# A change to a kernel

A Trainium2 kernel in raw Bass. Each change is traced through the code before it is run; then its result is given, and at the end why.

## The inputs

From the reference program:

~~~python
D_MODEL = 1024
BATCH = 1
SEQ = 256
DEPTH = 2
SSD_HEADS = 16
SSD_HEAD_DIM = 64
D_SSD = SSD_HEADS * SSD_HEAD_DIM
SSD_GROUPS = 2
SSD_STATE = 128
SSD_CONV = 4
SSD_CHUNK = 256
CONV_DIM = D_SSD + 2 * SSD_GROUPS * SSD_STATE
ATT_HEADS = 8
ATT_HEAD_DIM = 128
D_ATT = ATT_HEADS * ATT_HEAD_DIM
IDX_HEADS = 8
IDX_HEAD_DIM = 64
TOPK_MAX = 256
Q_BLOCK = 128
ROPE_THETA = 500000.0
ATT_ROPE_DIM = ATT_HEAD_DIM // 4
IDX_ROPE_DIM = IDX_HEAD_DIM // 4
D_MIX = D_SSD + D_ATT
D_FF = 2816
EPS = 1e-6
MIX_SPLITS = (D_SSD, CONV_DIM, SSD_HEADS, D_ATT, D_ATT, D_ATT,
              IDX_HEADS * IDX_HEAD_DIM, IDX_HEAD_DIM, IDX_HEADS)
SPLIT_POINTS = tuple(int(p) for p in np.cumsum(MIX_SPLITS)[:-1])
D_IN_PROJ = sum(MIX_SPLITS)
GRID_W = 64
CTX_LEN = 256
HEAD_DIM = 64
CONV_W = 512
CONV_K = 31
NA_HEADS = 8
NA_W = NA_HEADS * HEAD_DIM
NA_KH_MAX = 8
NA_KW = 16
NA_QCW = 16
NA_KCW = 32
NA_NCB = GRID_W // NA_QCW
GQA_Q_HEADS = 8
GQA_KV_HEADS = 2
N_BRANCH = 3
NEG = -1e30
def setup_inputs(seed=0):
    out = dict(first_inputs(seed))
    for name, value in second_inputs(seed + 1).items():
        if name != "x":
            out[name + "_2"] = value
    return out
def setup_inputs(seed=0):
    import zlib
    import numpy as np
    out = dict(_drawn_inputs(seed))
    spreads = {}
    factors = {'ssd_norm': 2.9,
     'norm_ffn2': 4.273,
     'final_norm': 2.768,
     'b_mod_2': 4.257,
     'norm1_g_2': 6.229,
     'norm2_g_2': 2.67,
     'conv_b_2': 8.0,
     'conv_ln_g_2': 6.093,
     'conv_ln_b_2': 8.0,
     'na_rpb_2': 8.0,
     'q_norm_g_2': 8.0,
     'k_norm_g_2': 8.0}
    for name, (base, spread) in spreads.items():
        noise = np.random.default_rng([zlib.crc32(name.encode()), seed]).standard_normal(out[name].shape)
        drawn = base * np.exp(spread * noise) if base else spread * noise
        out[name] = jnp.asarray(drawn.astype(out[name].dtype))
    for name, factor in factors.items():
        out[name] = (out[name] * factor).astype(out[name].dtype)
    return out
~~~

## The kernel

This version passes the check below. Parts that the changes do not touch are left out, as marked.

~~~python
from contextlib import ExitStack
import concourse.bass as bass
from concourse import mybir
F32 = mybir.dt.float32
F32R = mybir.dt.float32r
I32 = mybir.dt.int32
ALU = mybir.AluOpType
ACT = mybir.ActivationFunctionType
AX = mybir.AxisListType
P = 128
D = 1024
T = 256
KD = D // P
DEPTH = 2
FF = 2816
# ... lines 16 to 19 left out
SSD_H, SSD_P = 16, 64
# ... lines 21 to 23 left out
ATT_H = 8
TOPK = 64
COL_Z, COL_XBC, COL_DT, COL_QKV, COL_QI, COL_KI = 0, 1024, 2560, 2576, 5648, 6160
N_KW = 72
# ... lines 28 to 35 left out
GRID = 64
# ... lines 37 to 39 left out
NW = 6
SLOT = 2048
PC = 256
# ... lines 43 to 45 left out
NUP = 3
MIX_ORDER = [("xbc", 6), ("dt", 1), ("kw", 1), ("qidx", 2), ("z", 4), ("qkv", 12)]
# ... lines 48 to 56 stand in the diff
TP1 = 6.28125
TP2 = 0.0019350051879882812
TP3 = TWO_PI - TP1 - TP2
ROUND = 12582912.0
class At:
    def __init__(self, const=0, terms=()):
        self.const, self.terms = const, tuple(terms)
# ... lines 64 to 67 left out
    def times(self, m):
        return At(self.const * m, [(r, c * m) for r, c in self.terms])
    def over(self, m):
        assert all(c % m == 0 for _, c in self.terms)
        return At(self.const // m, [(r, c // m) for r, c in self.terms])
    @property
    def val(self):
        v = self.const
# ... lines 76 to 81 stand in the diff
        nonlocal item
        nonlocal thirds
        for i in range(FF_IN_PIECES):
            out.append((name + "_in", i, item + i))
        item += FF_IN_PIECES
        for i in range(FF_OUT_PIECES):
            out.append((name + "_out", i, item + i // 3 if i % 3 == 2 else ("third", thirds + i // 3 * 2 + i % 3)))
# ... lines 89 to 101 stand in the diff
    ff("ffn2")
    return out, item
LAYER1, ITEMS1 = layer_pieces()
PIECES1 = len(LAYER1)
# ... lines 106 to 121 stand in the diff
DVE_START, DVE_CHAIN1, POOL_CHAIN1 = 18, 93, 20
def halves_of(layer):
# ... lines 124 to 127 left out
def layer2_pieces(item, layer):
    out = []
    for name, n in PROJ2:
        for i in range(n):
            out.append((name, i, item + (i | 1 if name == "glu" else i)))
        item += n
    for br in BRANCH2:
        for i in range(4):
            out.append(("gate_" + br, i, item))
            item += 1
        for i in range(2):
            out.append(("branch_" + br, i, item + 1))
# ... lines 140 to 152 left out
PARAMS = {}
def param_rows():
    at = 0
# ... lines 156 to 164 left out
def program(nc, g, out):
    with ExitStack() as ctx:
        address = {}
        def sb(name, cols, dt=F32):
            address[name] = -(-nc.sbuf_base // 32) * 32
            return ctx.enter_context(nc.sbuf_tensor(name, [P, cols], dt))
        def sem(name):
            return ctx.enter_context(nc.semaphore(name))
        ring = sb("ring", NW * SLOT)
        xT = sb("xT", 2 * KD * T)[:, :].rearrange("p (h c t) -> p h c t", h=2, c=KD)
        hT_flat = sb("hT", 2 * KD * T)
        hT = hT_flat[:, :].rearrange("p (h c t) -> p h c t", h=2, c=KD)
        sq_flat = sb("sq", 2 * KD * T)
        sq = sq_flat[:, :].rearrange("p (h c t) -> p h c t", h=2, c=KD)
        R = sb("R", 12288)
        Q = sb("Q", 6144)
        G = sb("G", 3584)
        A2 = sb("A2", 2048)
        gkT = sb("gkT", 512)
        bias_na = sb("bias_na", 2 * T)[:, :].rearrange("p (b j) -> p b j", b=2)
        params = sb("params", PARAM_TILES * P)
        modraw = sb("modraw", DEPTH * 96)
        ident = sb("ident", P)
        ones = sb("ones", P)
        tri = sb("tri", 2 * T)[:, :].rearrange("p (s l) -> p s l", s=2)
        caus = sb("caus", 2 * T)[:, :].rearrange("p (s l) -> p s l", s=2)
        namask = sb("namask", T)
        gain_qk = sb("gain_qk", DEPTH * 2 * HD)[:, :].rearrange("p (l k d) -> p l k d", l=DEPTH, k=2)
# ... lines 193 to 199 stand in the diff
            return G[:, 0:KD * T].rearrange("p (h c t) -> p h c t", h=1, c=KD)
        slots = [ring[:, i * SLOT:(i + 1) * SLOT] for i in range(NW)]
# ... lines 202 to 208 left out
        hid_up, hid_low = [over(name, "R", i * KF * T, KF * T).rearrange("p (c t) -> p c t", c=KF)
                           for i, name in enumerate(("hid_up", "hid_low"))]
# ... lines 211 to 217 stand in the diff
        IW = 648
        idxt = R[:, 9264:9264 + 2 * IW].rearrange("p (s n) -> p s n", s=2)
        qiT = R[:, 10560:10560 + 1024].rearrange("p (c t) -> p c t", c=4)
        kiT = R[:, 11584:11584 + T]
        qkv = Q[:, :].rearrange("p (s n) -> p s n", s=2)
        qT = sq_flat[:, 0:2048].rearrange("p (h t) -> p h t", h=ATT_H)
        kT = sq_flat[:, 2048:4096].rearrange("p (h t) -> p h t", h=ATT_H)
# ... lines 225 to 232 left out
        def sm(i, kind):
            third = G[:, 2048:2560] if kind == "b1" else sq_flat[:, 0:512]
# ... lines 235 to 242 left out
        cin = R[:, 4096:4096 + KC2 * cin_pitch].rearrange("p (c t) -> p c t", c=KC2)
        cout = R[:, 8192:10240].rearrange("p (c t) -> p c t", c=KC2)
        naoT = R[:, 8192:10240].rearrange("p (c t) -> p c t", c=KC2)
        goT = R[:, 10240:12288].rearrange("p (c t) -> p c t", c=KC2)
        lnsq = R[:, 10240:12288].rearrange("p (c t) -> p c t", c=KC2)
# ... lines 248 to 257 left out
        angle = Q[:, 3072:3072 + 256].rearrange("p (i s f) -> p i s f", i=8, s=2)
        rp_raw = Q[:, 4096:4096 + 2 * RPB_C].rearrange("p (s c) -> p s c", s=2)
# ... lines 260 to 266 stand in the diff
        top8 = take(16).rearrange("p (s k) -> p s k", s=2)
        wi = take(16).rearrange("p (s k) -> p s k", s=2)
        dcol = take(16)
        mx, nmx, rsum, rinv = [take(6).rearrange("p (b s) -> p b s", b=3) for _ in range(4)]
# ... lines 271 to 277 stand in the diff
        cos2 = trig2[:, 0:64].rearrange("p (s r f) -> p s r f", s=2, r=2)
        sin2 = trig2[:, 64:128].rearrange("p (s r f) -> p s r f", s=2, r=2)
        freq_row = angle[:, 7, 0, :]
        root = pT[1]
        psum = [ctx.enter_context(nc.psum_tensor(f"bank{i}", [P, 512], F32)) for i in range(8)]
        pair = [(psum[0], psum[1]), (psum[2], psum[3])]
        M = psum[4:8]
        rpb_scratch = nc.dram_tensor("rpb_scratch", (DEPTH * 8 * RPB_R, PADC), F32, kind="Internal").ap()
        def pcol(name, i=0, layer=None, per=0):
            at = PARAMS[name][0] + i
            if layer is None:
                return params[:, at:at + 1]
            v = layer.times(per) + at
            return params[:, bass.ds(v.val, 1)] if v.terms else params[:, v.const:v.const + 1]
        landed = [sem(f"weights_landed{i}") for i in range(NW)]
        gemm_filled = sem("gemm_filled")
        pair_free = [sem("pair_free0"), sem("pair_free1")]
        ident_landed, consts_landed = sem("ident_landed"), sem("consts_landed")
# ... lines 296 to 302 stand in the diff
        sq_ready, ssq_filled, root_ready = sem("sq_ready"), sem("ssq_filled"), sem("root_ready")
# ... lines 304 to 361 left out
        mod = modraw[:, :].rearrange("p (l c v) -> p l c v", l=DEPTH, v=2)
# ... lines 363 to 395 left out
        def woven_before(layer, i, kind):
            what, b, n, part, parts = woven(layer).get(i - 1, (None, 0, 0, 0, 0))
            return (b, n) if what == kind and part == parts - 1 else None
        def filled(eng, item):
            eng.wait_ge(gemm_filled, (item + (FILLED_START + 1)).val)
        def evicted(eng, item):
            eng.wait_ge(pair_free[item.const % 2], (item.over(2) + 2).val)
        def all_evicted(eng, end):
            evicted(eng, end + (-1))
            evicted(eng, end + (-2))
        def piece_of(pos):
            return slots[pos.const % NW], landed[pos.const % NW]
        def apart(eng):
            eng.sem_inc(waits_apart, 1)
# ... lines 410 to 426 left out
        def _(sp):
            def load(pos, src, k, cols, before):
                slot, landed_here = piece_of(pos)
# ... lines 430 to 434 left out
                sp.dma_start(slot[:, 0:k * cols].rearrange("p (k n) -> p k n", k=k), src).then_inc(landed_here, 16)
            def rows(w, l):
                at = w[bass.ds(l.val, 1)] if l.terms else w[l.const:l.const + 1]
                return at.rearrange("a (k p) n -> p (a k) n", p=P)
            def layer1_source(name, i, l):
                if name in ("ffn1_in", "ffn2_in"):
                    w = rows(g["w_" + name], l)
                    at = (i // 2) * PC + (i % 2) * FF
# ... lines 443 to 454 left out
                at, n = {"xbc": (COL_XBC, PC), "dt": (COL_DT, SSD_H), "kw": (COL_KI, N_KW), "qidx": (COL_QI, PC),
# ... lines 456 to 489 left out
            for layer in range(DEPTH):
# ... lines 491 to 493 left out
                for name, i, end in pieces:
                    ends[pos] = ("third", At(end[1])) if isinstance(end, tuple) else At(end)
                    before = ends[pos - NW]
                    if name == "ffn_in":
                        at = (i // 2) * PC + (i % 2) * FF
# ... lines 499 to 515 left out
                    else:
                        at = {"glu": C2_A + (CONV2 if i % 2 == 0 else 0) + (i // 2) * PC - i * PC,
# ... lines 518 to 528 left out
        def _(pool):
# ... lines 530 to 541 left out
            def rotate(x1, x2, cos, sin, tmp, chain, ready):
# ... lines 543 to 546 left out
                chain(pool.tensor_tensor(x1, tmp[0], tmp[1], ALU.subtract))
                return pool.tensor_tensor(x2, tmp[2], tmp[3], ALU.add).then_inc(ready, 1)
# ... lines 549 to 555 stand in the diff
                all_evicted(pool, mix + 10)
                for s in range(2):
# ... lines 558 to 560 left out
                    rotate(v[:, :, 0:8], v[:, :, 8:16], cs_, sn_, tmp, chain, roped_idx)
                    pool.wait_ge(roped_idx, (l.times(4) + (2 * s + 1)).val)
# ... lines 563 to 569 stand in the diff
                    v = qkv[:, s, 0:2048].rearrange("p (h d) -> p h d", h=16)
                    cs_, sn_ = [t[:, s, :].unsqueeze(1).broadcast_to([P, 16, 16]) for t in (cos1, sin1)]
                    rotate(v[:, :, 0:16], v[:, :, 16:32], cs_, sn_, [rope1[:, n] for n in range(4)], chain, roped_qk)
                assert chain.n == POOL_CHAIN1, chain.n
            filled(pool, At((DEPTH - 1) * ITEMS1 + FF2_ITEM))
            pool.dma_start(ctx_stage, g["ctx_2"].rearrange("a (s p) n -> p (a s) n", p=P)).then_inc(ctx_landed, 16)
            chain = Chain(pool, pool_done, At(DEPTH * POOL_CHAIN1))
            item, unit, bias_n, used = ITEM2, UNITS1, 0, 0
            for layer in range(DEPTH):
# ... lines 579 to 581 left out
                all_evicted(pool, At(item))
# ... lines 583 to 606 left out
                def load_bias(n):
                    h, qt = n // 2, n % 2
                    if n >= 2:
                        pool.wait_ge(s_masked, unit + n - 1)
                    for rr in range(2):
                        first = (layer * 8 + h) * RPB_R + RPB_R // 2 - (2 * qt + rr)
                        src = bass.AP(rpb_scratch.tensor, first * PADC, [[1, GRID], [PADC, 4], [1, GRID]])
                        dst = bias_na[rr * GRID:(rr + 1) * GRID, n % 2, :].rearrange("p (a b) -> p a b", a=4)
                        pool.dma_start(dst, src).then_inc(bias_landed[n % 2], 16)
# ... lines 616 to 635 left out
        def _(act):
            act.dma_start(ident[:, :], g["c_ident"]).then_inc(ident_landed, 16)
# ... lines 638 to 640 left out
            for dst, name in ((ones[:, :], "c_ones"), (tri, "c_tri"), (caus, "c_caus"),
                              (namask[:, :], "c_namask"), (trig2[:, :], "c_trig2")):
                act.dma_start(dst, g[name]).then_inc(consts_landed, 16)
# ... lines 644 to 646 left out
            for dst, name in ((dt_bias_r, "dt_bias"), (exp_a, "a_log"), (dskip_r, "d_skip")):
                act.dma_start(dst, g[name].rearrange("l h -> (l h)").partition_broadcast(P))\
                   .then_inc(consts_landed, 16)
            act.dma_start(pos_int, g["positions"].rearrange("a (c p) -> (a c) p", p=P)).then_inc(consts_landed, 16)
# ... lines 651 to 656 stand in the diff
            act.wait_ge(angles_ready, 2)
            act.activation(sin1, angle[:, 2], ACT.Sin).then_inc(trig_ready, 1)
            act.activation(cos1, angle[:, 4], ACT.Sin).then_inc(trig_ready, 1)
            def item_done(first):
                return lambda i: evicted(act, first + i)
# ... lines 662 to 671 left out
            def split_up(f, p):
                slot, landed_here = piece_of(f.pos + p)
                act.wait_ge(landed_here, ((f.pos + p).over(NW).times(16) + 16).val)
                n = f.width(p)
                act.activation(uppers[p.const % NUP][:, 0:n], slot[:, 0:n], ACT.Copy).then_inc(up_ready, 1)
# ... lines 677 to 713 left out
            def take_item(it, dsts, func=ACT.Copy):
                for n, (dst, src) in enumerate(dsts):
                    ins = act.activation(dst, src, func)
                    if n == len(dsts) - 1:
                        ins.then_inc(pair_free[it.const % 2], 1)
            def banks(it):
                return pair[it.const % 2]
            def token_halves(bank):
                return bank[:, :].rearrange("p (s n) -> p s n", s=2)
# ... lines 723 to 736 left out
            def out_unit(u0, i, dst, rows_, n):
                act.wait_ge(o_filled, (u0 + (i + 1)).val)
                act.activation(dst, M[3][rows_, 0:n], ACT.Copy).then_inc(o_ready, 1)
            with act.Fori(0, DEPTH) as lr:
                l = layer_base(lr)
                items, poss = l.times(ITEMS1), l.times(PIECES1)
# ... lines 743 to 750 left out
                mix = items + MIX_ITEM
                squares(norm + 1, 1, item_done(mix + (-4)))
                for i in range(6):
                    it = mix + i
                    filled(act, it)
                    take_item(it, [(xraw[:, 2 * i + b, 3:3 + T], banks(it)[b][:, 0:T]) for b in range(2)])
                it = mix + 7
                filled(act, it)
                kw = banks(it)[0][:, 0:2 * N_KW].rearrange("p (s n) -> p s n", s=2)
                take_item(it, [(idxt[:, :, 512:576], kw[:, :, 0:64]), (idxt[:, :, 640:648], kw[:, :, 64:72])])
# ... lines 761 to 764 left out
                for i in range(2):
                    it = mix + (8 + i)
                    filled(act, it)
                    take_item(it, [(idxt[:, :, PC * i:PC * (i + 1)], token_halves(banks(it)[0]))])
                act.wait_ge(rp_stored, 16)
                for i in range(4):
                    it = mix + (10 + i)
                    filled(act, it)
                    take_item(it, [(zT[:, 2 * i + b, :], banks(it)[b][:, 0:T]) for b in range(2)], ACT.Silu)
# ... lines 774 to 791 stand in the diff
                    act.activation(dst, src.rearrange("p (c t) -> p c t", c=2) if w == 512 else src, ACT.Copy)\
                       .then_inc(idxT_ready, 1)
                for u in range(8):
                    act.wait_ge(logit_filled, (l.times(8) + (u + 1)).val)
                    if u >= 2:
                        act.wait_ge(score_step, (l.times(16) + 2 * (u - 1)).val)
                    for e in range(2):
# ... lines 799 to 806 stand in the diff
                    act.activation(xtok[:, s, 512 * q:512 * (q + 1)], M[(n + 1) % 4][:, :], ACT.Copy)\
                       .then_inc(xtok_ready, 1)
                for h in range(SSD_H + 2):
# ... lines 810 to 819 stand in the diff
                       .then_inc(ysq_ready, 1)
# ... lines 821 to 824 left out
                for j in range(8):
                    act.wait_ge(qkT_filled, (l.times(8) + (j + 1)).val)
                    dst = (qT if j < 4 else kT)[:, 2 * (j % 4):2 * (j % 4) + 2, :]
                    act.activation(dst, M[(j + 3) % 4][:, :].rearrange("p (h t) -> p h t", h=2), ACT.Copy)\
                       .then_inc(qkT_ready, 1)
                u0 = l.times(ATT_H)
# ... lines 831 to 838 stand in the diff
                        out_unit(u0, i - 3, yaT[:, i - 3, :], slice(0, P), T)
                f = SplitFFN(l.times(2) + 1, items + FF2_ITEM, poss + FF2_PIECE)
                squares(norm + 2, 1, item_done(items + (FF2_ITEM - 4)), f)
                ffn(f)
            squares(At(3 * DEPTH), 1, item_done(At(ITEM2 - 4)))
            item, pos, unit = ITEM2, PIECE2, UNITS1
            n_norm = 3 * DEPTH + 1
            def shift(scaled, layer, base, nh):
                for c in range(KD):
                    for hf in range(nh):
                        act.wait_ge(h_scaled, scaled * KD + c + 1)
                        ins = act.activation(hT[:, hf, c, :], hT[:, hf, c, :], ACT.Identity,
                                             bias=mod[:, layer, base + c, hf:hf + 1])
                    ins.then_inc(h_ready, 1)
            for layer in range(DEPTH):
# ... lines 854 to 942 left out
                for i in range(len(units) + 4):
# ... lines 944 to 947 left out
                    if 3 <= i < len(units) + 3:
                        kind, h, qt = units[i - 3]
                        dst = naoT if kind.startswith("na") else goT
# ... lines 951 to 967 left out
        def _(pe):
            pe.sem_inc(gemm_filled, FILLED_START)
# ... lines 970 to 972 left out
            def start_item(it):
                pe.wait_ge(pair_free[it.const % 2], (it.over(2) + 1).val)
                return pair[it.const % 2]
            def arrived(pos):
                slot, landed_here = piece_of(pos)
                pe.wait_ge(landed_here, (pos.over(NW).times(16) + 16).val)
                return slot
# ... lines 980 to 993 left out
            def glu_pieces(item, pos, nh, n_pairs):
                def one(it, ps):
                    w = [arrived(ps), arrived(ps + 1)]
                    for j in range(2):
                        bank = start_item(it + j)
# ... lines 999 to 1002 left out
                        mm.then_inc(gemm_filled, 1)
# ... lines 1004 to 1009 left out
            def ffn(f, h_before):
                def one(p):
                    it = f.item + p
                    bank = start_item(it)
# ... lines 1014 to 1022 left out
                    mm.then_inc(gemm_filled, 1)
# ... lines 1024 to 1030 left out
                for p in range(FF_IN_PIECES, FF_PIECES):
                    n, third = divmod(p - FF_IN_PIECES, 3)
                    it = f.item + (FF_IN_PIECES + n)
                    bank = start_item(it) if third == 0 else pair[it.const % 2]
# ... lines 1035 to 1044 left out
                    mm.then_inc(gemm_filled if third == 2 else third_used, 1)
            def form_b(it, w, rhs, cols, n_k, nT, first=0, part=0, parts=1):
                bank = start_item(it) if part == 0 else pair[it.const % 2]
# ... lines 1048 to 1052 left out
                if part == parts - 1:
                    mm.then_inc(gemm_filled, 1)
            def form_a(it, w, cols, n_tiles):
                bank = start_item(it)
                for s in range(n_tiles):
                    o = bank[s // 2][:, cols * (s % 2):cols * (s % 2 + 1)]
                    for k in range(KD):
                        mm = pe.matmul(o, hT[:, s // 2, k, 128 * (s % 2):128 * (s % 2 + 1)],
                                       w[:, k * cols:(k + 1) * cols], start=k == 0, stop=k == KD - 1)
                mm.then_inc(gemm_filled, 1)
            def attention(u0, units, s_mm, o_mm, after=None):
                n = len(units)
                for i in range(n + 3):
                    if i < n:
                        kind, h, qt = units[i]
                        if i >= 2:
                            pe.wait_ge(s_masked, (u0 + (i - 1)).val)
                        s_mm(M[i % 2], kind, h, qt).then_inc(s_filled, 1)
                    if after:
                        after(i)
                    if 2 <= i < n + 2:
                        j = i - 2
                        kind, two = units[j][0], units[j][0] not in ("na", "g")
# ... lines 1076 to 1082 left out
                    if i >= 3:
                        j = i - 3
                        kind, h, qt = units[j]
# ... lines 1086 to 1088 left out
                        o_mm(M[3], pT[j % 2], kind, h, qt).then_inc(o_filled, 1)
            pe.wait_ge(x_landed, 16)
            pe.wait_ge(ident_landed, 16)
            turned(stage)
            pe.wait_ge(params_landed, 16 * len(param_dmas()))
            for n in range(PARAM_TILES):
# ... lines 1095 to 1097 left out
                mm = pe.transpose(M[n // 4][:, 128 * (n % 4):128 * (n % 4) + rows_], prow[0:rows_, n, :],
                                  ident[0:rows_, 0:rows_])
                if n in (3, 4):
                    mm.then_inc(small_filled, 1)
            pe.wait_ge(x_ready, 6)
# ... lines 1103 to 1108 stand in the diff
                sum_squares(norm, 1)
                ffn(SplitFFN(l.times(2), items, poss), norm.times(KD))
                sum_squares(norm + 1, 1)
                pe.wait_ge(h_ready, ((norm + 1).times(KD) + KD).val)
                mix = items + MIX_ITEM
                n = 0
                for name, count in MIX_ORDER[:-1]:
                    for i in range(count):
                        w = arrived(poss + (MIX_PIECE + n))
                        if name in ("xbc", "z"):
                            form_b(mix + n, w, lambda k: hT[:, 0, k, :], PC, KD, T)
# ... lines 1120 to 1146 stand in the diff
                        c, s = 2 * n + q // 2, q % 2
                        mm = pe.transpose(M[n][:, 128 * q:128 * (q + 1)], idxt[:, s, 128 * c:128 * (c + 1)],
                                          ident[:, :])
                    mm.then_inc(idxT_filled, 1)
                for u in range(8):
# ... lines 1152 to 1156 left out
                    for e in range(2):
                        r = slice(HD * e, HD * (e + 1))
# ... lines 1159 to 1166 stand in the diff
                pe.matmul(M[0][:, 16:32], tri[:, 0, 128:256], adt[:, 0, :], start=True, stop=False)
                pe.matmul(M[0][:, 16:32], tri[:, 1, 128:256], adt[:, 1, :], start=False, stop=True)\
                  .then_inc(cs_filled, 1)
                pe.wait_ge(xconv_ready, (l.times(KC1) + KD).val)
                for n in range(4):
# ... lines 1172 to 1174 left out
                    for c in range(4):
                        mm = pe.transpose(M[(n + 1) % 4][:, 128 * c:128 * (c + 1)],
                                          xconv[:, 4 * q + c, 128 * s:128 * (s + 1)], ident[:, :])
# ... lines 1178 to 1185 left out
                for i in range(SSD_H + 1):
                    if i < SSD_H:
# ... lines 1188 to 1190 left out
                        if i >= 2:
                            pe.wait_ge(seg_ready, (l.times(SSD_H) + (i - 1)).val)
                        bank = M[i % 2]
                        pe.matmul(bank[:, 0:T], adt[:, 0, i:i + 1].to_broadcast([P, P]), tri[:, 0, :],
# ... lines 1195 to 1204 stand in the diff
                        if h >= 2:
                            pe.wait_ge(y_evicted, (l.times(SSD_H) + (h - 1)).val)
                        bank, c = M[2 + h % 2], h // 2
                        pe.matmul(bank[:, 0:T], xtok[:, 0, 128 * c:128 * (c + 1)], mt[h % 2][:, 0:T],
                                  start=True, stop=False)
                        pe.matmul(bank[:, 128:T], xtok[:, 1, 128 * c:128 * (c + 1)], mt[h % 2][:, T:384],
# ... lines 1211 to 1218 left out
                for j in range(8):
                    if j >= 4:
                        pe.wait_ge(qkT_ready, (l.times(8) + (j - 3)).val)
                    for q in range(4):
                        c, s = 2 * j + q // 2, q % 2
                        mm = pe.transpose(M[(j + 3) % 4][:, 128 * q:128 * (q + 1)], qkv[:, s, 128 * c:128 * (c + 1)],
                                          ident[:, :])
                    mm.then_inc(qkT_filled, 1)
                pe.wait_ge(qkT_ready, (l.times(8) + 8).val)
                def s_mm(bank, kind, h, qt):
                    for s in range(2):
                        mm = pe.matmul(bank[:, T * s:T * (s + 1)], qT[:, h, 128 * s:128 * (s + 1)], kT[:, h, :],
                                       start=True, stop=True)
                    return mm
                def o_mm(bank, probs, kind, h, qt):
                    for s in range(2):
                        mm = pe.matmul(bank[:, 0:T], qkv[:, s, 2 * D + 128 * h:2 * D + 128 * (h + 1)],
# ... lines 1236 to 1243 stand in the diff
                        mixer_output(MIXO_AT_UNITS.index(i), ysT)
                attention(l.times(ATT_H), [("b1", h, 0) for h in range(ATT_H)], s_mm, o_mm, between)
                pe.wait_ge(o_ready, (l.times(ATT_H) + ATT_H).val)
# ... lines 1247 to 1249 left out
                ffn(SplitFFN(l.times(2) + 1, items + FF2_ITEM, poss + FF2_PIECE), (norm + 2).times(KD))
# ... lines 1251 to 1254 left out
            item, pos, unit = ITEM2, PIECE2, UNITS1
            n_norm, n_h = 3 * DEPTH + 1, 3 * DEPTH
            for layer in range(DEPTH):
# ... lines 1258 to 1332 left out
                def between(i):
                    if i not in woven(layer):
                        return
                    what, b, n, part, parts = woven(layer)[i]
                    if what == "gate":
                        gates(b, n, part, parts)
                    else:
                        pe.wait_ge(o_ready, unit + len(units) // 2)
# ... lines 1341 to 1343 left out
                pe.wait_ge(o_ready, unit)
# ... lines 1345 to 1347 left out
                for i in range(4):
                    form_b(At(br + 24 + i), arrived(At(brp + 18 + i)), lambda k: y2[:, k, 0:nT], PC, KD, nT)
# ... lines 1350 to 1358 left out
            for n in range(4):
                s, q = n // 2, n % 2
                for c in range(4):
                    mm = pe.transpose(M[n][:, 128 * c:128 * (c + 1)], hT[:, 0, 4 * q + c, 128 * s:128 * (s + 1)],
                                      ident[:, :])
                mm.then_inc(outT_filled, 1)
        @block.vector
# ... lines 1366 to 1371 stand in the diff
                   .then_inc(x_ready, 2)
# ... lines 1373 to 1384 left out
            for k, quarter in ((1, 0.0), (3, 0.25)):
                start(dve.tensor_scalar(angle[:, k], angle[:, 0], 1 / TWO_PI, quarter, ALU.mult, ALU.add))
            start.settle()
            for k in (1, 3):
                start(dve.tensor_scalar(angle[:, k], angle[:, k], ROUND, None, ALU.add))
# ... lines 1390 to 1408 left out
            dve.wait_ge(cc_ready, 1)
# ... lines 1410 to 1420 left out
            def split_low(f, p):
                slot, _ = piece_of(f.pos + p)
# ... lines 1423 to 1426 left out
            def ffn(f, norm_n, gain, chain, residual_gain, half=0, shift=None):
# ... lines 1428 to 1464 left out
                with dve.Fori(0, full) as r:
                    for j in range(NW):
                        def chunk(v, b, n):
                            at = v[:, bass.ds(r * NW + (j - 1 + b), n), :]
# ... lines 1469 to 1497 left out
            def mask_unit(u0, i, kind, chain, bias_n=None):
                b, buf = i % 3, sm(i, kind)
                bank = M[i % 2]
# ... lines 1501 to 1514 left out
                else:
                    dve.tensor_scalar(buf, bank[:, :], HD_SCALE, None, ALU.mult).then_inc(s_masked, 1)
# ... lines 1517 to 1534 left out
            with dve.Fori(0, DEPTH) as lr:
                l = layer_base(lr)
                items, poss, norm = l.times(ITEMS1), l.times(PIECES1), l.times(3)
# ... lines 1538 to 1541 left out
                mix = items + MIX_ITEM
# ... lines 1543 to 1566 left out
                dve.tensor_tensor(dtr, pair[it.const % 2][0][:, 0:32].rearrange("p (s h) -> p s h", s=2),
                                  head_rows(dt_bias_r), ALU.add).then_inc(pair_free[it.const % 2], 1)
# ... lines 1569 to 1580 left out
                for u in range(8):
                    s = u // 4
                    dve.wait_ge(relu_ready, (l.times(8) + (u + 1)).val)
                    for e in range(2):
# ... lines 1585 to 1587 left out
                        dve.scalar_tensor_tensor(out=score[:, s, :], in0=relu_buf[:, u % 2, T * e:T * (e + 1)],
                                                 scalar=wi[:, s, h:h + 1],
                                                 in1=score[:, s, :] if h else caus[:, s, :], op0=ALU.mult,
                                                 op1=ALU.add).then_inc(score_step, 1)
# ... lines 1592 to 1690 left out
            for layer in range(DEPTH):
                for c, name in ((8, "norm1_g_2"), (32, "norm2_g_2")):
                    at = PARAMS[name][0] + KD * layer
# ... lines 1694 to 1696 left out
            item, unit, bias_n = ITEM2, UNITS1, 0
            glu0, pos = 0, PIECE2
            n_norm = 3 * DEPTH + 1
            for layer in range(DEPTH):
# ... lines 1701 to 1712 left out
                for k in range(TAPS2):
                    if k:
                        chain.settle()
                    for c in range(KC2):
                        src = bass.AP(R, 4096 + c * cin_pitch + k, [[12288, P], [HALO + T, nh], [1, T]])
                        dst = cout[:, c, 0:nT].rearrange("p (h t) -> p h t", h=nh)
# ... lines 1719 to 1832 left out
~~~

## The check

Each version is built for the chip and then run in the instruction-level simulator with its race detector on. The run must end, and the outputs must be finite and agree with the reference within bounds. A version can fail by a data race, a semaphore race, a deadlock, NaN or inf, wrong values, a read of memory that it has not written, or a refusal by the build. The simulator fills memory that was never written with NaN and refuses most reads of bytes that still belong to an earlier tile.

## Change 1, to the kernel above

~~~diff
--- before.py
+++ after.py
@@ -48,9 +48,9 @@
 MIX_IN_PIECES = sum(n for _, n in MIX_ORDER)
 MIX_OUT_PIECES = 8
 BEFORE_QKV = MIX_IN_PIECES - 12
-MOD_ITEMS = 6
-MOD_PIECES = 4 * MOD_ITEMS
-MOD_ALL_ITEMS = 2 * MOD_ITEMS
+MOD_PIECES = 24
+MOD_TURNS = MOD_PIECES // 4
+MOD_W = 32
 THIRDS = 8
 FILLED_START = 4
 TWO_PI = 6.283185307179586
@@ -76,6 +76,26 @@
         for r, c in self.terms:
             v = r * c + v
         return v
+QKV_AT = [("logit", 2), ("logit", 5)] + [("head", i) for i in (0, 1, 2, 3, 4, 5, 7, 9, 11, 13)]
+MOD_AT = [("logit", u) for u in (0, 1, 3, 4, 6, 7)] + [("head", i) for i in range(SSD_H)] + [("unit", 0), ("unit", 1)]
+LAST_TURN_AT = ("unit", 3)
+def mix_fills():
+    out = {}
+    slots = [("logit", u) for u in range(8)] + [("head", i) for i in range(SSD_H)] + [("unit", i) for i in range(ATT_H)]
+    for slot in slots:
+        fills = out.setdefault(slot, [])
+        if slot in QKV_AT:
+            fills.append(("qkv", QKV_AT.index(slot)))
+        if slot in MOD_AT:
+            n = MOD_AT.index(slot)
+            fills.append(("mod", n))
+            if n >= 4 and n % 4 == 1:
+                fills.append(("turn", n // 4 - 1))
+        if slot == LAST_TURN_AT:
+            fills.append(("turn", MOD_TURNS - 1))
+    return out
+FILLS = mix_fills()
+assert len(QKV_AT) == 12 and len(MOD_AT) == MOD_PIECES
 def layer_pieces():
     out, item, thirds = [], 0, 0
     def ff(name):
@@ -89,13 +109,15 @@
         item += FF_OUT_PIECES // 3
         thirds += THIRDS
     ff("ffn1")
-    for name, n in MIX_ORDER:
+    for name, n in MIX_ORDER[:-1]:
         for i in range(n):
             out.append((name, i, item))
             item += 1
-    for i in range(MOD_PIECES):
-        out.append(("mod", i, item + i // 4 * 2))
-    item += MOD_ALL_ITEMS
+    for fills in FILLS.values():
+        for what, i in fills:
+            if what != "turn":
+                out.append((what, i, item))
+            item += 1
     for i in range(MIX_OUT_PIECES):
         out.append(("mix_out", i, item + i))
     item += MIX_OUT_PIECES
@@ -106,16 +128,24 @@
 assert PIECES1 % NW == 0 and ITEMS1 % 2 == 0
 MIX_ITEM = FF_IN_PIECES + FF_OUT_PIECES // 3
 MIX_PIECE = FF_IN_PIECES + FF_OUT_PIECES
-MOD_ITEM, MOD_PIECE = MIX_ITEM + MIX_IN_PIECES, MIX_PIECE + MIX_IN_PIECES
-MIXO_ITEM, MIXO_PIECE = MOD_ITEM + MOD_ALL_ITEMS, MOD_PIECE + MOD_PIECES
+MIXO_ITEM = MIX_ITEM + MIX_IN_PIECES + MOD_PIECES + MOD_TURNS
+MIXO_PIECE = MIX_PIECE + MIX_IN_PIECES + MOD_PIECES
+def fill_tables():
+    item_of, piece_of_fill = {}, {}
+    item, piece = MIX_ITEM + BEFORE_QKV, MIX_PIECE + BEFORE_QKV
+    for fills in FILLS.values():
+        for fill in fills:
+            item_of[fill] = item
+            item += 1
+            if fill[0] != "turn":
+                piece_of_fill[fill] = piece
+                piece += 1
+    assert item == MIXO_ITEM and piece == MIXO_PIECE
+    return item_of, piece_of_fill
+FILL_ITEM, FILL_PIECE = fill_tables()
 FF2_ITEM, FF2_PIECE = MIXO_ITEM + MIX_OUT_PIECES, MIXO_PIECE + MIX_OUT_PIECES
 PROJ2 = [("glu", 4), ("gkv", 1), ("gq", 2), ("nak", 2), ("naq", 2), ("nav", 2)]
 BRANCH2 = ["a", "b", "c"]
-QKV_AT_LOGITS = (2, 5)
-QKV_AT_HEADS = tuple(range(10))
-MOD_AT_HEADS = tuple(range(10, 17))
-MOD_AT_UNITS = tuple(range(5))
-assert len(MOD_AT_HEADS) + len(MOD_AT_UNITS) == MOD_ALL_ITEMS
 MIXO_AT_UNITS = (4, 5, 6, 7)
 TOPK_AT_HEADS = tuple(range(1, 1 + TOPK // 8))
 N_CONSTS = 12
@@ -193,7 +223,7 @@
         rows16 = sb("rows16", 6 * SSD_H)
         trig1 = sb("trig1", 4 * 16)
         trig2 = sb("trig2", 4 * 32)
-        small = sb("small", 320)
+        small = sb("small", 568)
         def squares_of(nh):
             if nh == 2:
                 return sq
@@ -211,7 +241,7 @@
         hid_whole = R[:, KF * T:2 * KF * T].rearrange("p (c t) -> p c t", c=KF)
         XP = 260
         xraw = R[:, 0:KC1 * XP].rearrange("p (c t) -> p c t", c=KC1)
-        mod_rows = R[0:2, 0:1024]
+        mod_rows = [R[:, 1024 * i:1024 * (i + 1)] for i in range(2)]
         xconv = R[:, 3120:3120 + KC1 * T].rearrange("p (c t) -> p c t", c=KC1)
         xtok = R[:, 6192:6192 + 2 * D].rearrange("p (s n) -> p s n", s=2)
         cbm = R[:, 8240:8240 + 1024].rearrange("p (g s l) -> p g s l", g=2, s=2)
@@ -260,7 +290,7 @@
         rp_pad = Q[:, 3584:3584 + 2 * PADC].rearrange("p (s n) -> p s n", s=2)
         def take(n):
             take.at += n
-            assert take.at <= 320
+            assert take.at <= 568
             return small[:, take.at - n:take.at]
         take.at = 0
         dtr, dte, dt, adt, cs = [take(32).rearrange("p (s h) -> p s h", s=2) for _ in range(5)]
@@ -271,7 +301,8 @@
         gss = take(40).rearrange("p (s h) -> p s h", s=4)
         pos_col = take(2)
         eps_col = take(1)
-        cc = take(16).rearrange("p (c v) -> p c v", v=2)
+        cc = take(KD * MOD_W).rearrange("p (c v) -> p c v", v=MOD_W)
+        mod_sum = take(2)
         dt_bias_r, exp_a, dskip_r = [rows16[:, 32 * i:32 * (i + 1)] for i in range(3)]
         cos1 = trig1[:, 0:32].rearrange("p (s f) -> p s f", s=2)
         sin1 = trig1[:, 32:64].rearrange("p (s f) -> p s f", s=2)
@@ -296,7 +327,7 @@
         params_landed = sem("params_landed")
         pos_float, small_filled, params_ready = sem("pos_float"), sem("small_filled"), sem("params_ready")
         trig_ready, angles_ready = sem("trig_ready"), sem("angles_ready")
-        cc_ready = sem("cc_ready")
+        cc_ready, cc_zeroed, mod_sum_ready = sem("cc_ready"), sem("cc_zeroed"), sem("mod_sum_ready")
         x_landed, ctx_landed = sem("x_landed"), sem("ctx_landed")
         stage_free = sem("stage_free")
         x_turned, x_ready, ctx_ready = sem("x_turned"), sem("x_ready"), sem("ctx_ready")
@@ -549,7 +580,8 @@
             with pool.Fori(0, DEPTH) as lr:
                 l = layer_base(lr)
                 chain = Chain(pool, pool_done, l.times(POOL_CHAIN1))
-                mix = l.times(ITEMS1) + MIX_ITEM
+                items = l.times(ITEMS1)
+                mix = items + MIX_ITEM
                 all_evicted(pool, mix)
                 apart(pool)
                 pool.memset(xraw[:, :, 0:TAPS1 - 1], 0.0).then_inc(pad_ready, 1)
@@ -563,7 +595,7 @@
                     chain.settle()
                     apart(pool)
                     pool.tensor_copy(idxt[:, s, 576:640], idxt[:, s, 512:576]).then_inc(roped_idx, 1)
-                all_evicted(pool, mix + (BEFORE_QKV + 8))
+                all_evicted(pool, items + (FILL_ITEM["qkv", 7] + 1))
                 for s in range(2):
                     if s:
                         pool.wait_ge(roped_qk, (l.times(2) + 1).val)
@@ -651,6 +683,7 @@
             act.wait_ge(consts_landed, 16 * N_CONSTS)
             act.activation(exp_a, exp_a, ACT.Exp).then_inc(cc_ready, 1)
             act.wait_ge(params_ready, 3)
+            act.wait_ge(cc_zeroed, 1)
             for v, name in enumerate(("c_2", "c_ctx_2")):
                 at = PARAMS[name][0]
                 act.activation(cc[:, :, v], params[:, at:at + KD], ACT.Silu).then_inc(cc_ready, 1)
@@ -774,18 +807,18 @@
                     for c in range(3 * i, 3 * i + 3):
                         act.wait_ge(conv_ready, (l.times(KC1) + (c + 1)).val)
                         act.activation(xconv[:, c, :], xconv[:, c, :], ACT.Silu).then_inc(xconv_ready, 1)
-                def take_qkv(n):
-                    it = mix + (BEFORE_QKV + n)
-                    filled(act, it)
-                    take_item(it, [(qkv[:, :, PC * n:PC * (n + 1)], token_halves(banks(it)[0]))])
-                def take_mod(n):
-                    it = items + (MOD_ITEM + n)
-                    filled(act, it)
-                    if n % 2:
-                        dst = modraw[:, bass.ds(l.times(96).val + 16 * (n // 2), 16)]
-                        take_item(it, [(dst, banks(it)[0][:, 0:16])])
-                    else:
-                        take_item(it, [(mod_rows[:, 512 * b:512 * (b + 1)], banks(it)[b][0:2, :]) for b in range(2)])
+                def take_fills(kind, i):
+                    for what, n in FILLS.get((kind, i), ()):
+                        it = items + FILL_ITEM[what, n]
+                        filled(act, it)
+                        if what == "qkv":
+                            take_item(it, [(qkv[:, :, PC * n:PC * (n + 1)], token_halves(banks(it)[0]))])
+                        elif what == "mod":
+                            take_item(it, [(mod_rows[n // 4 % 2][:, PC * (n % 4):PC * (n % 4 + 1)],
+                                            banks(it)[0][:, 0:PC])])
+                        else:
+                            dst = modraw[:, bass.ds(l.times(96).val + 16 * n, 16)]
+                            take_item(it, [(dst, banks(it)[0][:, 0:16])])
                 for n, (dst, w) in enumerate(((qiT[:, 0:2, :], 512), (qiT[:, 2:4, :], 512), (kiT, T))):
                     act.wait_ge(idxT_filled, (l.times(3) + (n + 1)).val)
                     src = M[n][:, 0:w]
@@ -799,8 +832,8 @@
                         ins = act.activation(relu_buf[:, u % 2, T * e:T * (e + 1)], M[2 * e + u % 2][:, 0:T], ACT.Relu,
                                              scale=IDX_SCALE)
                     ins.then_inc(relu_ready, 1)
-                    if u - 1 in QKV_AT_LOGITS:
-                        take_qkv(QKV_AT_LOGITS.index(u - 1))
+                    take_fills("logit", u - 1)
+                take_fills("logit", 7)
                 for n in range(4):
                     s, q = n // 2, n % 2
                     act.wait_ge(xtok_filled, (l.times(4) + (n + 1)).val)
@@ -810,10 +843,7 @@
                     if h < SSD_H:
                         act.wait_ge(seg_ready, (l.times(SSD_H) + (h + 1)).val)
                         act.activation(seg[h % 2], seg[h % 2], ACT.Exp).then_inc(decay_ready, 1)
-                    if h - 1 in QKV_AT_HEADS:
-                        take_qkv(len(QKV_AT_LOGITS) + QKV_AT_HEADS.index(h - 1))
-                    if h - 1 in MOD_AT_HEADS:
-                        take_mod(MOD_AT_HEADS.index(h - 1))
+                    take_fills("head", h - 1)
                 for gr in range(2):
                     act.wait_ge(y_gated, (l.times(KD) + 4 * (gr + 1)).val)
                     act.activation(zT[:, 4 * gr:4 * gr + 4, :], ysT[:, 4 * gr:4 * gr + 4, :], ACT.Square)\
@@ -831,8 +861,7 @@
                 for i in range(ATT_H + 3):
                     if i < ATT_H:
                         exp_unit(u0, i, "b1")
-                    if i - 1 in MOD_AT_UNITS:
-                        take_mod(len(MOD_AT_HEADS) + MOD_AT_UNITS.index(i - 1))
+                    take_fills("unit", i - 1)
                     if 2 <= i < ATT_H + 2:
                         turn_unit(u0, i - 2)
                     if i >= 3:
@@ -1103,6 +1132,7 @@
             pe.wait_ge(pos_float, 1)
             pe.transpose(M[2][:, 0:2], pos_row, ident[0:2, 0:2]).then_inc(small_filled, 1)
             pe.wait_ge(cc_ready, 3)
+            pe.wait_ge(mod_sum_ready, 1)
             with pe.Fori(0, DEPTH) as lr:
                 l = layer_base(lr)
                 items, poss, norm = l.times(ITEMS1), l.times(PIECES1), l.times(3)
@@ -1120,27 +1150,30 @@
                         else:
                             form_a(mix + n, w, {"dt": SSD_H, "kw": N_KW}.get(name, PC), 2)
                         n += 1
-                def qkv_columns(n):
-                    form_a(mix + (BEFORE_QKV + n), arrived(poss + (MIX_PIECE + BEFORE_QKV + n)), PC, 2)
                 def mixer_output(n, src):
                     form_b(items + (MIXO_ITEM + n), arrived(poss + (MIXO_PIECE + n)), lambda k: src[:, k, :], PC, KD, T)
-                def modulation(n):
-                    it = items + (MOD_ITEM + n)
-                    m, turn = divmod(n, 2)
-                    bank = start_item(it)
-                    if turn:
-                        evicted(pe, it + (-1))
-                        apart(pe)
-                        for c in range(8):
-                            mm = pe.transpose(bank[0][:, 2 * c:2 * c + 2], mod_rows[:, 128 * c:128 * (c + 1)],
-                                              ident[0:2, 0:2])
-                    else:
-                        for q in range(4):
-                            w = arrived(poss + (MOD_PIECE + 4 * m + q))
+                def fill(kind, i):
+                    for what, n in FILLS.get((kind, i), ()):
+                        it = items + FILL_ITEM[what, n]
+                        if what == "qkv":
+                            form_a(it, arrived(poss + FILL_PIECE[what, n]), PC, 2)
+                        elif what == "mod":
+                            w = arrived(poss + FILL_PIECE[what, n])
+                            bank = start_item(it)[0]
                             for k in range(KD):
-                                mm = pe.matmul(bank[q // 2][0:2, PC * (q % 2):PC * (q % 2 + 1)], cc[:, k, :],
-                                               w[:, k * PC:(k + 1) * PC], start=k == 0, stop=k == KD - 1)
-                    mm.then_inc(gemm_filled, 1)
+                                j = MOD_W * (k % 4)
+                                mm = pe.matmul(bank[j:j + MOD_W, 0:PC], cc[:, k, :], w[:, k * PC:(k + 1) * PC],
+                                               start=k < 4, stop=k >= 4)
+                            mm.then_inc(gemm_filled, 1)
+                        else:
+                            bank = start_item(it)[0]
+                            evicted(pe, items + FILL_ITEM["mod", 4 * n + 3])
+                            apart(pe)
+                            for c in range(8):
+                                mm = pe.matmul(bank[:, 2 * c:2 * c + 2],
+                                               mod_rows[n % 2][:, 128 * c:128 * (c + 1)], mod_sum,
+                                               start=True, stop=True)
+                            mm.then_inc(gemm_filled, 1)
                 pe.wait_ge(roped_idx, (l.times(4) + 4).val)
                 for n in range(3):
                     for q in range(4 if n < 2 else 2):
@@ -1159,8 +1192,7 @@
                         mm = pe.matmul(M[2 * e + u % 2][:, 0:T], qiT[r, c, 128 * s:128 * (s + 1)], kiT[r, :],
                                        start=True, stop=True)
                     mm.then_inc(logit_filled, 1)
-                    if u in QKV_AT_LOGITS:
-                        qkv_columns(QKV_AT_LOGITS.index(u))
+                    fill("logit", u)
                 pe.wait_ge(relu_ready, (l.times(8) + 8).val)
                 pe.wait_ge(adt_ready, (l + 1).val)
                 pe.matmul(M[0][:, 0:16], tri[:, 0, 0:128], adt[:, 0, :], start=True, stop=True)
@@ -1195,10 +1227,7 @@
                                   start=True, stop=False)
                         pe.matmul(bank[:, 128:T], adt[:, 1, i:i + 1].to_broadcast([P, P]), tri[:, 1, 128:T],
                                   start=False, stop=True).then_inc(csrow_filled, 1)
-                    if i in QKV_AT_HEADS:
-                        qkv_columns(len(QKV_AT_LOGITS) + QKV_AT_HEADS.index(i))
-                    if i in MOD_AT_HEADS:
-                        modulation(MOD_AT_HEADS.index(i))
+                    fill("head", i)
                     if i >= 1:
                         h = i - 1
                         pe.wait_ge(mt_ready, (l.times(SSD_H) + (h + 1)).val)
@@ -1236,8 +1265,7 @@
                                        probs[:, T * s:T * (s + 1)], start=s == 0, stop=s == 1)
                     return mm
                 def between(i):
-                    if i in MOD_AT_UNITS:
-                        modulation(len(MOD_AT_HEADS) + MOD_AT_UNITS.index(i))
+                    fill("unit", i)
                     if i in MIXO_AT_UNITS:
                         if i == MIXO_AT_UNITS[0]:
                             pe.wait_ge(ys_ready, (l + 1).val)
@@ -1366,6 +1394,10 @@
         def _(dve):
             start = Chain(dve, dve_done)
             start(dve.memset(eps_col, EPS))
+            dve.memset(cc, 0.0).then_inc(cc_zeroed, 1)
+            dve.wait_ge(ident_landed, 16)
+            dve.tensor_reduce(mod_sum, ident[:, :].rearrange("p (j v) -> p v j", v=MOD_W)[:, 0:2, :], AX.X, ALU.add)\
+               .then_inc(mod_sum_ready, 1)
             for j in range(4):
                 dve.wait_ge(x_turned, j + 1)
                 dve.tensor_copy(xT[:, 0, 2 * j:2 * j + 2, :], M[j][:, :].rearrange("p (c t) -> p c t", c=2))\
~~~

### Trace

1. Hunks in order.
 - Constants: MOD_ITEMS and MOD_ALL_ITEMS go; MOD_PIECES=24, MOD_TURNS=6, MOD_W=32.
 - QKV_AT, MOD_AT, LAST_TURN_AT and FILLS give each logit, head and unit slot a list of fills.
 - `layer_pieces` numbers items and pieces in FILLS order; FILL_ITEM and FILL_PIECE follow.
 - `small` grows from 320 to 568 columns; `mod_rows` becomes two [128,1024] areas at R 0:2048; `cc` is [P,8,32]; `mod_sum` is new.
 - Semaphores cc_zeroed and mod_sum_ready are new.
 - Pool's wait before the qkv rope is renumbered.
 - ACT: a wait on cc_zeroed, and `take_fills` after logits, heads and units.
 - PE: a wait on mod_sum_ready, and `fill` in the same slots; mod matmuls go to four PSUM quadrants, and turns become matmuls by `mod_sum`.
 - DVE: memset of `cc`, reduce of `ident` into `mod_sum`.

2. Space. The columns of the printed sb calls, PARAM_TILES taken as 5 from `if n in (3, 4)`: 12288+3·4096+12288+6144+3584+2048+512+512+640+192+128+128+512+512+256+256+96+64+128+568 = 53144. That is 212576 bytes, against about 212,800. It fits by a little over 200 bytes. `take` needs 240+2 more columns, and 248 were added.

3. Is `mod_sum` right? `ident` viewed as "p (j v) -> p v j" with v=32, sliced 0:2 and summed over four j, gives 1 where p%32==v. A turn gives out[m,v] = sum over p of mod_rows[p,m]·mod_sum[p,v], which adds the four quadrants' partial sums. The other rows are products with zeros of `cc`, and finite. The arithmetic holds.

4. Does anyone read `cc` too early? DVE's memset increments cc_zeroed; ACT runs `act.wait_ge(cc_zeroed, 1)` before both Silu writes, and PE waits for cc_ready 3. `mod_sum` is guarded by mod_sum_ready, after ident_landed. These are closed by those waits.

5. Accumulation flags. k=0..3 start in quadrants 0, 32, 64 and 96, and k=4..7 add to the same quadrants. The Trainium skill's PSUM page says that first_mm clears bits only in the bank's quadrants that the output touches, so the later starts leave the first sums alone. The start partitions 0/32/64/96 are legal column tiles.

6. Are `mod_rows` free at logit 0? xraw is R 0:3120. ACT waits for conv_ready in its loop over channels before the logits, in its own program order. Whether some other buffer lies in R 1024:2048 is in left-out lines; no verdict rests on it.

7. Item numbers, relative to MIX_ITEM+BEFORE_QKV. Logits: 0 mod0, 1 mod1, 2 qkv0, 3 mod2, 4 mod3, 5 qkv1, 6 mod4, 7 mod5, 8 turn0. head0: 9 qkv2, 10 mod6. head1: 11 qkv3, 12 mod7. head2: 13 qkv4, 14 mod8. head3: 15 qkv5, 16 mod9, 17 turn1 (9%4==1, 9//4−1=1). At the end: 37 mod21, 38 turn4, units 39 mod22, 40 mod23, 41 turn5. The total of 42 is 12+24+6, so the asserts hold. The growth of 18 keeps ITEMS1 even.

8. Do logits make progress? `start_item(it)` waits for the eviction of item it−2. At logit 2, item 2 needs item 0, which ACT takes at u=1 after logit_filled 2; this is already given. At logit 7, turn0 (8) needs item 6, which ACT takes at u=7 after logit_filled 8, which PE incremented before `fill("logit", 7)`. `evicted` of mod3 (item 4) came at u=5. ACT then takes 7 and 8 with `take_fills("logit", 7)`. No cycle here.

9. Heads 0 to 2. Head 0: items 9 and 10 need 7 and 8, taken. Head 1: item 11 needs 9, taken by ACT at h=1 after seg_ready 2, whose source is the csrow that PE issued at i=1 before the fill; item 12 needs 10, the same trip. Head 2: 13 and 14 need 11 and 12, taken at h=2 after seg_ready 3. Every wait reaches back one head.

10. Head 3 has three fills but there are only two pairs. PE at i=3: item 15 needs 13 and item 16 needs 14, both taken at ACT's h=3. Then turn1: `bank = start_item(it)[0]` with item 17 waits for the eviction of item 15, which is qkv5 of this same head 3. Does ACT take head 3's fills without needing PE to go on?

11. ACT takes them by `take_fills("head", h - 1)` at h=4. In front of that stands `act.wait_ge(seg_ready, (l.times(SSD_H) + (h + 1)).val)`, 5 in the first layer. DVE's producing line is left out, but the count's meaning is printed: PE waits for `seg_ready` i−1 before it rewrites `M[i % 2]`, so count h+1 marks head h's bank as consumed. Count 5 therefore needs head 4's csrow in M[0], written by PE at i=4, whose last matmul has `.then_inc(csrow_filled, 1)`. PE is still inside `fill("head", 3)` at i=3.

12. The cycle: PE (turn1 of head 3) waits for pair_free from ACT at h=4; ACT waits for seg_ready 5 from DVE; DVE needs csrow 5 from PE at i=4. Could another engine release item 15's pair? Its only eviction is ACT's `take_item` for qkv5. The old code had one item per head, so each start reached back two heads; the new lists lose that slack.

13. The other three-item slots, heads 7 and 11 (qkv8, mod13, turn2; qkv10, mod17, turn3), have the same shape, but head 3 comes first. Head 15 has only mod21 and turn4, and unit 3 only turn5, whose `evicted` of mod23 is met by ACT at i=2.

14. Pool's wait is for FILL_ITEM["qkv",7]+1 = 21, so items 20 and 19 are evicted: q and k columns 0:2048 complete. It never gets that far, but the number is right.

15. Weighing: arithmetic, flags, initialisation and space close. The three-fill slot at head 3 of the first layer blocks on every schedule, since it is a cycle of program order and semaphores. A possible overlap in R is unseen and only possible. The forecast is that the run stops with PE, ACT and DVE waiting on each other.

Verdict before the run: it deadlocks (chance of passing: 4 in 100).

### Result

The version deadlocked.

~~~text
DeadlockException: Deadlock detected!
simulate(): machine quiescent with 8 timeline(s) still parked — deadlock:
  Core 0: PE waits for ACT, ACT waits for DVE, DVE waits for PE.
  The program has branches, so an instruction said to be still to come may never run.
  Core 0: PE is stuck at I-6603 (EventSemaphore, just before kernel.py:1173): pair_free1 (Sem108) is 28 and must be >= 29. ACT I-2450 (Activation, kernel.py:749) adds 1 on each pass of its loop, and ACT is stuck in that loop at I-2712; 107 more instructions would add to it.
  Core 0: ACT is stuck at I-2712 (Activation, kernel.py:845): seg_ready (Sem155) is 4 and must be >= 5. DVE I-15590 (TensorScalarPtr, kernel.py:1662) adds 1 on each pass of its loop, and DVE is stuck in that loop at I-15667; 15 more instructions would add to it.
  Core 0: DVE is stuck at I-15667 (TensorScalarPtr, kernel.py:1660): csrow_filled (Sem154) is 4 and must be >= 5. PE I-6458 (Matmult, kernel.py:1228) adds 1 on each pass of its loop, and PE is stuck in that loop at I-6603; 15 more instructions would add to it.
  Core 0: PL is stuck at I-1765 (RegisterAlu, just before kernel.py:576): pair_free0 (Sem107) is 29 and must be >= 32. ACT I-2236 (Activation, kernel.py:725) adds 1 on each pass of its loop, and ACT is stuck in that loop at I-2712; 107 more instructions would add to it.
  Core 0: SP is stuck at I-690 (EventSemaphore, just before kernel.py:466): gemm_filled (Sem106) is 61 
~~~

## Trying a fix

Steps 10 to 12 found it: PE's pair_free1 at 28 of 29 is turn1 behind qkv5, ACT's seg_ready is 4 of 5, and DVE's csrow_filled is 4 of 5. Heads 7 and 11 repeat it. Each head needs at most two fills; moving qkv preserves turn order.

~~~diff
--- before.py
+++ after.py
@@ -77,5 +77,5 @@
             v = r * c + v
         return v
-QKV_AT = [("logit", 2), ("logit", 5)] + [("head", i) for i in (0, 1, 2, 3, 4, 5, 7, 9, 11, 13)]
+QKV_AT = [("logit", 2), ("logit", 5)] + [("head", i) for i in (0, 1, 2, 4, 5, 6, 8, 9, 12, 13)]
 MOD_AT = [("logit", u) for u in (0, 1, 3, 4, 6, 7)] + [("head", i) for i in range(SSD_H)] + [("unit", 0), ("unit", 1)]
 LAST_TURN_AT = ("unit", 3)
~~~

Heads 3, 7 and 11 now hold one mod and one turn, so every start reaches back to a pair that ACT took a head earlier. There are still 12 qkv and 42 fills, and the tables renumber Pool's wait to items 20 and 21. Turns keep their places before mod_rows is overwritten. The remaining risks are an unseen tenant of R 0:2048 during the logits, and the first run of the turn matmuls at later heads. Chance of passing: 77 in 100.

The patched version passed the check.

The run confirms that with the three crowded heads relieved the kernel finishes with right values; no chip ran it. The patch cures the fault by moving work and adds no wait. All 12 qkv, 24 mod and 6 turn fills stay. It moves qkv5, qkv6, qkv7, qkv8 and qkv10 one head later; with qkv7, Pool's wait moves from head 5 to head 6. Not every start reaches back just one head: in head 11 mod17 reaches back two, to mod15 of head 9, which is safe as well. No other slot in the printed tables holds three fills.

## Why change 1 failed

The rule comes from the code's `start_item`: with two pairs, a start needs the eviction of the item two before it, so the third fill of a slot needs the first. ACT takes a head's fills only on its next trip. Before the change each head held one item. A chip, not run here, would hang too: the waits are real and nothing can satisfy them, which the Trainium skill's page on debugging hangs lists as a usual cause.

The trace in hindsight. The forecast was right, and by the true cause; steps 10 to 12 decided it. The fill numbers of step 7, the 212576 bytes of step 2 and Pool's 21 in step 14 recount. Step 2 rested on a guessed PARAM_TILES of 5, step 6 on unseen buffers in R, and step 11 on DVE's left-out line, which the message confirms. The patched version keeps these layouts and passes, so the doubts of steps 2 and 6 are settled for the check. Heads 7 and 11 of step 13 were never reached in the failing version; in the patched version each has two fills.

To carry over. When fills are redistributed over slots of a PE loop that shares two PSUM pairs, list the items per slot: a third item in one slot needs the first one's eviction, so check whether the evicting engine reaches it only after a later PE trip.
